# A change to a kernel

A Trainium2 kernel in raw Bass. Each change is traced through the code before it is run; then its result is given, and at the end why.

## The inputs

From the reference program:

~~~python
D_MODEL = 1024
BATCH = 1
SEQ = 512
DEPTH = 1
N_META = 16
N_HEADS = 8
HEAD_DIM = 128
ATTN_WIDTH = N_HEADS * HEAD_DIM
N_IDX_HEADS = 8
IDX_DIM = 64
TOPK_MAX = 256
CONV_WIDTH = D_MODEL
CONV_K = 3
D_FF = ((8 * D_MODEL // 3 + 255) // 256) * 256
Q_BLOCK = 128
EPS = 1e-6
IDX_SCALE = (N_IDX_HEADS ** -0.5) * (IDX_DIM ** -0.5)
_PROJ_SIZES = [ATTN_WIDTH, ATTN_WIDTH, ATTN_WIDTH,
               N_IDX_HEADS * IDX_DIM, IDX_DIM, N_IDX_HEADS,
               CONV_WIDTH, CONV_WIDTH, CONV_WIDTH,
               D_MODEL, D_MODEL]
PROJ_WIDTH = int(sum(_PROJ_SIZES))
PROJ_SPLITS = [int(s) for s in np.cumsum(_PROJ_SIZES)[:-1]]
CHUNK = 64
MIX = D_MODEL
W_LRU = MIX // 2
LRU_BLOCKS = 8
LRU_BW = W_LRU // LRU_BLOCKS
LRU_C = 8.0
CONV_A = 4
SB_HEADS = 4
SB_DH = MIX // 4 // SB_HEADS
SB_W = SB_HEADS * SB_DH
DF_HEADS = 4
DF_DV = MIX // 4 // DF_HEADS
DF_DQK = DF_DV // 2
DF_W = DF_HEADS * DF_DV
D_FF_2 = ((8 * D_MODEL // 3 + 255) // 256) * 256
CONV_FF = 3
def setup_inputs(seed=0):
    out = dict(first_inputs(seed))
    for name, value in second_inputs(seed + 1).items():
        if name != "x":
            out[name + "_2"] = value
    return out
def setup_inputs(seed=0):
    import zlib
    import numpy as np
    out = dict(_drawn_inputs(seed))
    spreads = {}
    factors = {'norm_ffn_g': 3.501,
     'norm1_g_2': 3.212,
     'conv_a_b_2': 8.476,
     'b_rgate_2': 35.903,
     'b_igate_2': 33.338,
     'lam_k1_2': 8.0,
     'subln_g_2': 28.665,
     'norm2_g_2': 11.413,
     'conv_ff_b_2': 23.593,
     'final_g_2': 22.953}
    for name, (base, spread) in spreads.items():
        noise = np.random.default_rng([zlib.crc32(name.encode()), seed]).standard_normal(out[name].shape)
        drawn = base * np.exp(spread * noise) if base else spread * noise
        out[name] = __import__('jax').numpy.asarray(drawn.astype(out[name].dtype))
    for name, factor in factors.items():
        out[name] = (out[name] * factor).astype(out[name].dtype)
    return out
~~~

## The kernel

This version passes the check below. Parts that the changes do not touch are left out, as marked.

~~~python
from contextlib import ExitStack
import numpy as np
import concourse.bass as bass
from concourse import mybir
F32 = mybir.dt.float32
F32R = mybir.dt.float32r
I32 = mybir.dt.int32
ALU = mybir.AluOpType
ACT = mybir.ActivationFunctionType
AX = mybir.AxisListType
P = 128
D = 1024
# ... lines 13 to 21 left out
QB = T // P
# ... lines 23 to 56 left out
    if _owner == "both":
        _n["dve"] += _count // 3
        _n["act"] += _count * 2 // 3
    else:
        _n[_owner] += _count
    _p += _count
PANELS = _p
ORDER = [s[0] for s in STAGES]
SLOTS = 4
FOUR_DEEP = {"co", "ao", "wo", "xa", "dqk"} | {f"{s}{g}" for s in ("gu", "dn", "gv", "ed") for g in range(3)}
TWO_DEEP = ("dv", "ya", "sv", "sqk", "wo2a")
DF_UNITS = [(2 * c + h, b) for c in range(2) for b in range(QB) for h in range(2)]
DF_PAIRS = len(DF_UNITS) // 2
# ... lines 70 to 76 stand in the diff
SBO = [0, 512, 1024, 896]
SBT = sum(SBW)
M2_KC = 6
V_MIX, V_CW, V_FFN, V_FIN, V_N1, V_CAW, V_CAB, V_BR, V_BI, V_LAM, V_N2, V_FIN2, V_ROWS = 0, 8, 32, 40, 48, 56, 72, 76, 80, 84, 88, 96, 104
def two_blocks(nc, x, meta_tokens, norm_mix_g, w_in, w_attn_out, conv_w, w_conv_out, w_out, norm_ffn_g, w_gate,
               w_up, w_down, norm_final_g, norm1_g, w_in_2, conv_a_w, conv_a_b, w_rgate, b_rgate,
               w_igate, b_igate, lru_lambda, lam_q1, lam_k1, lam_q2, lam_k2, subln_g,
               w_out_2, norm2_g, w_ff_up, conv_ff_w, conv_ff_b, w_ff_down, final_g, out):
    with ExitStack() as ctx:
        def sem(name):
            return ctx.enter_context(nc.semaphore(name))
        top = [(nc.sbuf_base + 255) // 256 * 256]
        def region(nbytes):
# ... lines 90 to 92 left out
        def place(reg, name, shape, dt=F32):
            nbytes = int(np.prod(shape[1:])) * 4
            t = nc.alloc_sbuf_tensor_at(name, shape, dt, offset=reg[0])
            reg[0] += (nbytes + 31) // 32 * 32
            assert reg[0] <= reg[1], (name, reg)
            return t
        def again(reg, start):
            return [start, reg[1]]
# ... lines 101 to 106 left out
        WL = place(again(r_weights, w0), "WL", [P, SLOTS, KC, P], F32R)
        ident = solo("ident", [P, P])
        ones = solo("ones", [P, P])
        tri = solo("tri", [P, P])
        unseen = solo("unseen", [P, P])
        nones = solo("nones", [P, P])
        hide = solo("hide", [P, P])
        VEC = solo("VEC", [P, 3, P])
        eps_t = solo("eps_t", [P, 1])
# ... lines 116 to 123 left out
        small = solo("small", [P, 128])
# ... lines 125 to 132 left out
        rb2 = again(r_b, b0)
# ... lines 134 to 136 left out
        rb3 = again(r_b, b0)
        AH = place(rb3, "AH", [P, KC, T], F32R)
        AL = place(rb3, "AL", [P, KC, T], F32R)
        PT2_AT = b0 + 2 * 4 * KC * T
        PT2 = place(again(r_b, PT2_AT), "PT2", [P, 2, T])
        rb4 = again(r_b, b0)
        RP = place(rb4, "RP", [P, 4, T])
        IP = place(rb4, "IP", [P, 4, T])
        TH = place(rb4, "TH", [P, 4, T])
        VT2 = place(again(r_b, b0 + 4 * (KC + 6) * T), "VT2", [P, 2, T])
        r_q = region(4 * KC * T + 64)
        q0 = r_q[0]
        QT = place(r_q, "QT", [P, HEADS, T])
        rq2 = again(r_q, q0)
# ... lines 151 to 156 stand in the diff
        rx2 = again(r_x, x0)
        GB = place(rx2, "GB", [P, KC, T])
        rx3 = again(r_x, x0)
        SQK = place(rx3, "SQK", [P, 4, T])
        DQK = place(rx3, "DQK", [P, 4, T])
        r_u = region(4 * KC * N)
        u0 = r_u[0]
        U = place(r_u, "U", [P, KC, N])
        SQX = place(again(r_u, u0), "SQX", [P, 2, QB, T])
        ru2 = again(r_u, u0)
        H = place(ru2, "H", [P, KC, T])
        r_g = region(4 * KC * T)
        g0 = r_g[0]
        GA = place(r_g, "GA", [P, KC, T])
        rg2 = again(r_g, g0)
# ... lines 172 to 174 left out
        rg3 = again(r_g, g0)
        V2 = place(rg3, "V2", [P, QB, 512])
        GY = place(rg3, "GY", [P, 4, T])
        HG = place(again(r_g, g0), "HG", [P, KC, T])
# ... lines 179 to 181 left out
        rs2 = again(r_s, s0)
        rs3 = again(r_s, s0)
        RF = place(rs3, "RF", [P, T])
        BIAS = place(rs3, "BIAS", [P, 2, T])
        rs2 = again(r_s, s0 + 4 * T)
        WR = place(rs2, "WR", [P, 2, 4, P])
        R = place(rs2, "R", [P, T])
        r_t = region(4 * (4 * T + QB * 256 + 2 * T + 4 * T))
        t0 = r_t[0]
        DG = place(r_t, "DG", [P, N])
        SQM = place(r_t, "SQM", [META, D])
        TM = place(r_t, "TM", [P, KC, META])
        rt2 = again(r_t, t0)
        RL = place(rt2, "RL", [P, 2, N])
        VTT = place(rt2, "VTT", [P, 2, N])
        rt3 = again(r_t, t0)
# ... lines 198 to 200 left out
        QS = place(rt3, "QS", [P, 2, P])
        YS = place(rt3, "YS", [P, 2, P])
        rt4 = again(r_t, t0)
        SG = place(rt4, "SG", [P, 2, T])
        T1 = place(rt4, "T1", [P, 4, T])
        T2 = place(rt4, "T2", [P, 2, T])
        rt9 = again(r_t, t0)
        SQB = place(rt9, "SQB", [P, 2, T])
        SSB = place(rt9, "SSB", [P, T])
        SQ8 = place(again(r_t, t0), "SQ8", [P, KC, T])
        SQT = place(rt4, "SQT", [P, 2, T])
        SS = place(rt4, "SS", [P, T])
        ROOT = place(rt4, "ROOT", [P, T])
# ... lines 214 to 220 stand in the diff
        DISTI = place(rt8, "DISTI", [P, T], I32)
        top[0] = (top[0] + 255) // 256 * 256
        r_a = region(2 * 4 * KC * N)
        a0 = r_a[0]
        X_AT = r_a[1] - 2 * 4 * KC * WIDE + 4 * (WIDE - N)
        assert (X_AT + 4 * META) % 256 == 0 and X_AT >= t0 + 4 * 10 * T
        r_operand = [X_AT, r_a[1] + 4 * (WIDE - N)]
        XH = place(r_operand, "XH", [P, KC, WIDE], F32R)
        XL = place(r_operand, "XL", [P, KC, WIDE], F32R)
        ra2 = again(r_a, a0)
        BH = place(ra2, "BH", [P, KC, T], F32R)
        BL = place(ra2, "BL", [P, KC, T], F32R)
        OUT = place(again(r_a, a0), "OUT", [P, QB, D])
        assert top[0] + 4 * (WIDE - N) <= nc.sbuf_usable_end, top
        PS = ctx.enter_context(nc.psum_tensor("PS", [P, 8, BANK], F32))
        PJ = PS[:, 0:4, :].rearrange("p (s h) n -> p s h n", s=2)
        PX, PB = PS[:, 4:6, :], PS[:, 6:8, :]
        PB6, PB7 = PS[:, 6, :], PS[:, 7, :]
        OUT_BANKS = [PX[:, :, :], PB[:, :, :], PJ[:, 1], PJ[:, 0]]
# ... lines 240 to 245 stand in the diff
        V_TURN = [PS[:, 2, :], PS[:, 3, :], PS[:, 2, :], PS[:, 3, :]]
        DF_S = PS[:, 4:8, :]
        DF_T = [PS[:, 2, :], PS[:, 3, :]]
        OC_TURN = [PS[:, 5, :], PS[:, 6, :]]
        WO2_BANKS = [PS[:, b, :] for b in (3, 6, 4, 7)]
        SUM_SQUARES = PS[:, 5, :]
        SCALED = [PX[:, 0, :], PX[:, 1, :], PB6, PB7]
        PX_flat = PX[:, :, :].rearrange("p a n -> p (a n)")
        h_scratch = nc.dram_tensor("h_scratch", (P, KC, T), F32).ap()
        raw_loaded = [sem(f"raw_loaded{i}") for i in range(SLOTS)]
        w_hi = sem("w_hi")
        w_ready = sem("w_ready")
# ... lines 258 to 292 left out
        qs_ready, qk_done, logits_ready, max_ready = sem("qs_ready"), sem("qk_done"), sem("logits_ready"), sem("max_ready")
        exp_done, rinv_ready, p_turned, pt_ready = sem("exp_done"), sem("rinv_ready"), sem("p_turned"), sem("pt_ready")
        pv_done, ys_ready, y_turned, y_ready = sem("pv_done"), sem("ys_ready"), sem("y_turned"), sem("y_ready")
        v_padded, p_padded = sem("v_padded"), sem("p_padded")
        mixed_ready = sem("mixed_ready")
        tanh_ready, ff_step, conv_base = sem("tanh_ready"), sem("ff_step"), sem("conv_base")
        small_loaded, wr_cleared = sem("small_loaded"), sem("wr_cleared")
        act_step, dve_step = sem("act_step"), sem("dve_step")
        cl_ready, lam_e = sem("cl_ready"), sem("lam_e")
        lam_sum, cl_exp = sem("lam_sum"), sem("cl_exp")
        xc_ready, rg_done, rg_tanh = sem("xc_ready"), sem("rg_done"), sem("rg_tanh")
        lru_a, lru_q, lru_root = sem("lru_a"), sem("lru_q"), sem("lru_root")
        xc_base = sem("xc_base")
# ... lines 306 to 311 stand in the diff
            sem(n) for n in ("df_qk", "df_max", "df_exp", "df_p", "df_turned", "df_pt", "df_pv", "df_o"))
        oc_sq, oc_root, oc_ready, oc_turned = sem("oc_sq"), sem("oc_root"), sem("oc_ready"), sem("oc_turned")
        wo2_out, wo2_free = sem("wo2_out"), sem("wo2_free")
        hg_ready, out_ready_dve = sem("hg_ready"), sem("out_ready_dve")
        out_turned, out_ready, stored = sem("out_turned"), sem("out_ready"), sem("stored")
        block = ctx.enter_context(nc.Block())
        def pick(t, i):
            return t[:, bass.ds(i, 1)].rearrange("p o n -> p (o n)")
        def bank_of(name, i):
            p = FIRST[name] + i
            if name in TWO_DEEP:
                return PJ[:, 0, p % 2, :]
            return PJ[:, p % 2, p % 4 // 2 if name in FOUR_DEEP else 0, :]
# ... lines 325 to 353 left out
        def _(sp):
# ... lines 355 to 360 left out
            def load(slot, src, free):
                if free is not None:
# ... lines 363 to 446 left out
        def _(pool):
# ... lines 448 to 450 left out
            pool.memset(eps_t[:], EPS).then_inc(const_step, 1)
# ... lines 452 to 454 left out
            pool.memset(nones[:], -1.0).then_inc(const_step, 1)
# ... lines 456 to 459 left out
            pool.affine_select(out=tri[:], in_=nones[:], compare_op=ALU.is_ge, fill=0.0, base=0,
# ... lines 461 to 466 left out
            def split(slot, loaded, p, kc):
# ... lines 468 to 471 left out
                nc.gpsimd.tensor_tensor(WL[:, slot, 0:kc], RAW[:, slot, 0:kc], WH[:, slot, 0:kc].bitcast(F32), ALU.subtract).then_inc(w_ready, 1)
# ... lines 473 to 491 left out
        def _(pe):
            mm = nc.tensor.matmul
# ... lines 494 to 497 left out
            def panel(name, i, at, rhs, ready, wide=0, rows=P, kc=KC, ks=None, owner=None, fresh=False):
                s, w_at = slot_of(name, i), weights_of(name, i)
                rh, rl = rhs
                ks = range(kc) if ks is None else ks
                if ks[0] == 0:
                    pe.wait_ge(w_ready, at + (FIRST[name] + 1))
                    who = owner or OWNER[name]
                    if owner is None:
# ... lines 506 to 509 left out
                for k in ks:
                    for n, (w, a) in enumerate(parts):
                        if ready is not None and n == 0 and k == kc - 1:
                            pe.wait_ge(a_hi if ready[0] is a_lo else b_hi, ready[1] + k + 1)
                        elif ready is not None and (n == 0 or n == 2 and k == kc - 1):
                            pe.wait_ge(ready[0], ready[1] + k + 1)
                        st, sp_ = k == 0 and n == 0, k == kc - 1 and n == 2
                        if wide:
                            for h in range(2):
                                into = PX if name == "ki" else PJ[:, s]
                                last = mm(into[0:rows, h, 0:wide], w[:, w_at, k, 0:rows], a[:, k, h * wide:(h + 1) * wide], start=st, stop=sp_)
                        else:
                            last = mm(bank_of(name, i)[0:rows], w[:, w_at, k, 0:rows], a[:, k, :], start=st, stop=sp_)
# ... lines 523 to 581 left out
            def late_sum(name):
                pe.wait_ge(ss_added[name], KC + 2)
                mm(PX[:, 0, 0:T], ones[:], SS[:], start=True, stop=True).then_inc(ss_summed[name], 1)
# ... lines 585 to 595 left out
            for k in range(KC):
# ... lines 597 to 603 left out
                if k == KC - 1:
# ... lines 605 to 607 left out
                    mm(RSTD_MIX, ones[:], DG[:, 0:T], start=True, stop=True).then_inc(mix_turned, 1)
                    mm(RSTD_META, ones[0:META, :], DG[0:META, T:N], start=True, stop=True).then_inc(mix_turned, 1)
# ... lines 610 to 646 left out
            def index_product(n):
# ... lines 648 to 655 left out
                last = mm(dst[:, 0:min(EXT[b], BANK)], lhs, KI[r:r + 64, 0:min(EXT[b], BANK)], start=True, stop=True)
                if EXT[b] > BANK:
                    last = mm(dst[:, BANK:EXT[b]], lhs, KI[r:r + 64, BANK:EXT[b]], start=True, stop=True)
# ... lines 659 to 690 left out
            def qk(i, r, u):
# ... lines 692 to 695 left out
                last = mm(PX[:, 0, 0:min(EXT[b], BANK)], QS[:, u % 2], head[:, 0:min(EXT[b], BANK)], start=True, stop=True)
                if EXT[b] > BANK:
                    last = mm(PX[:, 1, 0:EXT[b] - BANK], QS[:, u % 2], head[:, BANK:EXT[b]], start=True, stop=True)
# ... lines 699 to 706 left out
            def pv(i, r, u):
# ... lines 708 to 711 left out
                for t in range(b + 1):
                    mm(PB7[:, 0:P], PT[:, u % 2, t * P:(t + 1) * P], V[:, t, at], start=t == 0, stop=False)
                mm(PB7[:, 0:P], PT[:, u % 2, 4 * P:5 * P], V[:, b + 1, at],
# ... lines 715 to 748 left out
            def between_sums():
                pe.wait_ge(ss_added["n1"], KC + 2)
                mm(PX[:, 0, 0:T], ones[:], SS[:], start=True, stop=True)
                mm(PX[:, 1, 0:T], ones[:], SSB[:], start=True, stop=True).then_inc(ss_summed["n1"], 1)
# ... lines 753 to 755 left out
            for c in range(COUNT["dqk"]):
# ... lines 757 to 760 left out
                for g in range(2):
                    mm(RGATE[g], WR[:, g, c, :], XC[:, c, :], start=True, stop=True).then_inc(rg_done, 1)
# ... lines 763 to 768 left out
                last.then_inc(v2_turned, 1)
            def sb_logits(c):
                pe.wait_ge(freed["dve"], LETGO["sqk"]["dve"] + 4)
                if c == 0:
                    pe.wait_ge(df_o, len(DF_UNITS))
                    pe.wait_ge(v2_ready, 4)
                    pe.wait_ge(a_lo, M2["df1"])
                else:
                    pe.wait_ge(a_lo, M2["sb1"])
                for i in SB_SEGS:
                    for h in range(2):
                        r = 64 * h
                        last = mm(SB_SET[h][:, SBO[i]:SBO[i] + SBW[i]], SQK[r:r + 64, 2 + c, i * P:(i + 1) * P], SQK[r:r + 64, c, i * P:T],
# ... lines 782 to 794 stand in the diff
                    for h in range(2):
                        r, n = 64 * h, 2 * c + h
                        last = mm(SB_SET[h][r:r + 64, i * P:T], V2[:, i, n * 64:(n + 1) * 64], SBX[:, h, SBO[i]:SBO[i] + SBW[i]],
                                  start=i == 0, stop=True, skip_group_check=True)
                        if i == QB - 1:
                            last.then_inc(sb_pv, 1)
            def df_scores(d):
                n, b = DF_UNITS[2 * d]
                if d == 0:
                    pe.wait_ge(freed["dve"], LETGO["dv"]["dve"])
                    pe.wait_ge(rg_tanh, 8)
                else:
                    pe.wait_ge(df_max, 4 * d)
                for m in range(4):
                    r = 32 * m
                    last = mm(DF_S[:, m, 0:(b + 1) * P], DQK[r:r + 32, n // 2, b * P:(b + 1) * P], DQK[r:r + 32, 2 + n // 2, 0:(b + 1) * P],
# ... lines 811 to 824 left out
            def df_out(u):
                n, b = DF_UNITS[u]
                pe.wait_ge(df_pt, u + 1)
                for t in range(b + 1):
                    last = mm(DF_T[u % 2][:, 0:64], PT2[:, u % 2, t * P:(t + 1) * P], V2[:, t, 256 + n * 64:256 + (n + 1) * 64],
                              start=t == 0, stop=t == b)
                last.then_inc(df_pv, 1)
            done = 0
            def projection_chunks(upto):
                for s in range(done, upto):
# ... lines 835 to 842 left out
            done = projection_chunks(3)
            df_scores(1)
            done = projection_chunks(5)
            turn_values(1)
            done = projection_chunks(DF_UPTO[0])
            for d in range(1, DF_PAIRS + 1):
# ... lines 849 to 852 left out
                done = projection_chunks(done + DF_BETWEEN)
                df_out(2 * d - 2)
                df_out(2 * d - 1)
                if d in (DF_PAIRS - 2, DF_PAIRS - 1):
                    done = projection_chunks(DF_UPTO[d] - 2)
                    turn_values(2 + d - (DF_PAIRS - 2))
                done = projection_chunks(DF_UPTO[d])
# ... lines 860 to 864 left out
            def last_rows(j, b, k):
# ... lines 866 to 868 left out
                for n, (w, a) in enumerate(((WH, AH), (WH, AL), (WL, AH))):
                    last = mm(WO2_BANKS[b], w[:, s, 4 * k + b, :], a[:, M2_KC + k, :], start=k == 0 and n == 0, stop=k == 1 and n == 2)
                if k == 1:
                    last.then_inc(panel_done if b == 3 else wo2_out, 1)
            done = projection_chunks(DF_UPTO[-1] + 8)
            turn_out(0)
            turn_out(1)
            done = projection_chunks(len(BESIDE_DF) * KC)
            pe.wait_ge(a_lo, M2["lru"])
            done = 0
            def output_chunks(upto):
                for s in range(done, upto):
                    panel("wo2a", s // M2_KC, s // M2_KC, a_t, None, kc=M2_KC, ks=[s % M2_KC])
                return upto
            done = output_chunks(SB_UPTO["start"])
# ... lines 884 to 891 stand in the diff
            for j in range(COUNT["wo2b"]):
                pe.wait_ge(w_ready, FIRST["wo2b"] + j + 1)
                if j == 0:
                    for b in range(4):
                        last_rows(0, b, 0)
                    pe.wait_ge(a_lo, M2["sb3"])
                    for b in range(4):
                        last_rows(0, b, 1)
                else:
                    for b in range(4):
                        for k in range(2):
                            last_rows(1, b, k)
            for g, (c0, n) in enumerate(GROUPS):
# ... lines 905 to 909 left out
            def totals(squares, first):
                for b in range(QB):
                    last = mm(TOTALS[:, b:b + 1], squares[:, b * P:(b + 1) * P], ones[:, 0:1], start=first and b == 0, stop=not first,
                              skip_group_check=True)
# ... lines 914 to 931 left out
        def _(act):
# ... lines 933 to 938 left out
            go(small[:, 127:128], eps_t[:], ACT.Sqrt)
# ... lines 940 to 942 left out
            def residual_rows(k):
                act.wait_ge(xt_done, k + 1)
                go(H0[:, k], ROWS_T[k], ACT.Copy).then_inc(h0_ready, 1)
            def high(k):
                act.wait_ge(mix_normed, k + 1)
                go(XH[:, k, META:N], NORMED[k % 2], ACT.Copy).then_inc(a_hi, 1)
            for h in range(2):
# ... lines 950 to 952 left out
                if h == 0:
                    act.wait_ge(gain_turned, 1)
                    go(VEC[:, 0, V_MIX:V_MIX + KC], EARLY[:, P:P + KC], ACT.Copy).then_inc(gain_ready, 1)
                    residual_rows(0)
            act.wait_ge(sq_total, 1)
            go(small[:, 79:84], small[:, 74:79], ACT.Sqrt, bias=eps_t[:], scale=1.0 / D).then_inc(root_ready, 1)
            residual_rows(1)
            act.wait_ge(rstd_mix, 1)
            for t in range(2, QB):
                go(DG[:, t * P:(t + 1) * P], ident[:], ACT.Copy, scale=small[:, 84 + t:85 + t]).then_inc(dg_act, 1)
            for k in range(2, 6):
                residual_rows(k)
            high(0)
            act.wait_ge(meta_normed, 1)
            go(XH[:, :, 0:META], META_NORMED, ACT.Copy).then_inc(meta_hi, 1)
            residual_rows(6)
            high(1)
            residual_rows(7)
            for k in range(2, KC):
                high(k)
# ... lines 973 to 979 left out
            go(cols(KI[0:64, :], N), PX[0:64, :, 0:HALF], ACT.Copy).then_inc(ki_ready, 1)
            go(cols(WIT[64:72, :], N), PX[64:72, :, 0:HALF], ACT.Copy).then_inc(freed["act"], 1)
            act.wait_ge(ki_ready, 1)
            act.dma_start(KI[64:128, :], KI[0:64, :]).then_inc(ki_twin, 16)
            def copies(name, dst, wide=False):
                with act.Fori(0, COUNT[name] // 2) as i:
                    for j in range(2):
                        s = slot_of(name, j)
                        after(name, i * 2 + j)
                        if wide:
                            go(cols(dst(i * 2 + j), N), PJ[:, s, :, 0:HALF], ACT.Copy).then_inc(freed["act"], 1)
                        else:
                            go(dst(i * 2 + j), PJ[:, s, 0, :], ACT.Copy).then_inc(freed["act"], 1)
            copies("qi", lambda c: pick(QI, c))
            act.wait_ge(vec_done, 1)
            go(VEC[:, 0, KC:V_ROWS], PB7[:, KC:V_ROWS], ACT.Copy)
            for t in (1, 2):
                last = go(VEC[:, t, 0:4 * FFC], PB7[:, t * P:t * P + 4 * FFC], ACT.Copy)
            last.then_inc(vec_ready, 1)
            for c in range(COUNT["q"]):
# ... lines 1000 to 1007 left out
                go(QT[:, c], PJ[:, slot_of("q", c), 0, :], ACT.Copy).then_inc(freed["act"], 1)
            copies("k", lambda c: pick(KT, c), wide=True)
            def v_copy(par, c):
                after("v", c)
                go(cols(VTT[:, par, :], N), PJ[:, slot_of("v", par), :, 0:HALF], ACT.Copy).then_inc(freed["act"], 1)
            def v_values(c):
                act.wait_ge(v_turned, c + 1)
                at = bass.ds(c * P, P)
                go(V[:, 0:4, at], PX[:, 0, :].rearrange("p (t d) -> p t d", t=4), ACT.Copy)
                go(V[0:META, 4, at], PX[0:META, 1, 0:P], ACT.Copy).then_inc(v_ready, 1)
# ... lines 1018 to 1028 left out
            go(small[:, 4:8], small[:, 0:4], ACT.Exp, scale=-1.0).then_inc(cl_exp, 1)
            act.wait_ge(lam_sum, 1)
            go(small[:, 42:44], small[:, 40:42], ACT.Exp).then_inc(lam_e, 1)
            with act.Fori(0, COUNT["cu"] // 2) as i:
                for j in range(2):
                    after("cu", i * 2 + j)
                    go(conv_cols(i * 2 + j), PJ[:, slot_of("cu", j), :, 0:CONV_HALF], ACT.Copy).then_inc(freed["act"], 1)
# ... lines 1036 to 1039 left out
            def gate_turns(i, last=False):
                def stage_q(u):
# ... lines 1042 to 1045 left out
                    go(QS[:, u % 2], QT[:, bass.ds(i * 2 + j, 1), b * P:(b + 1) * P].rearrange("p o n -> p (o n)"),
                       ACT.Copy, scale=ATT_SCALE).then_inc(qs_ready, 1)
                stage_q(0)
                stage_q(1)
                for s in range(NU + 4):
# ... lines 1051 to 1055 left out
                    if 0 <= s - 3 < NU:
# ... lines 1057 to 1059 left out
                        go(QT[:, bass.ds(i * 2 + units[u][0], 1), units[u][1] * P:(units[u][1] + 1) * P].rearrange("p o n -> p (o n)"),
                           TURNED_Y[:, 0:P], ACT.Copy).then_inc(y_ready, 1)
                    if 0 <= s - 1 < NU:
# ... lines 1063 to 1065 left out
                        go(PT[:, u % 2, 0:(b + 1) * P], PB6[:, 0:(b + 1) * P], ACT.Copy)
                        go(PT[0:META, u % 2, 4 * P:5 * P], TAIL_P[0:META, 0:P], ACT.Copy).then_inc(pt_ready, 1)
                    if s < NU:
                        b = units[s][1]
                        act.wait_ge(max_ready, i * NU + (s + 1))
                        go(LT[:, s % 2, 0:EXT[b]], LT[:, s % 2, 0:EXT[b]], ACT.Exp, bias=NMX[:, s % 2:s % 2 + 1],
# ... lines 1072 to 1074 left out
                    if last and s in (NU, NU + 1):
                        act.wait_ge(qk_done, HEADS * QB)
                        act.wait_ge(freed["dve"], LETGO["co"]["dve"])
                        for k in halves()[s - NU]:
                            go(AH[:, k], U[:, k, META:N], ACT.Copy).then_inc(a_hi, 1)
# ... lines 1080 to 1084 left out
            for k in range(KC):
                go(BH[:, k], QT[:, k], ACT.Copy).then_inc(b_hi, 1)
# ... lines 1087 to 1091 left out
            with act.Fori(0, 4) as i:
                for j in range(2):
                    act.wait_ge(mixed_ready, i * 2 + (j + 1))
                    go(pick(AH, i * 2 + j), pick(GB, i * 2 + j), ACT.Copy).then_inc(a_hi, 1)
            def feed(norm_name, stage_name, gain, dst, hi, per=1):
                with act.Fori(0, KC // 2) as i:
                    for j in range(2):
# ... lines 1099 to 1103 left out
                        if dst is not None:
# ... lines 1105 to 1109 left out
            def root(name):
                act.wait_ge(ss_summed[name], 1)
                go(ROOT[:], PX[:, 0, 0:T], ACT.Sqrt, bias=eps_t[:], scale=1.0 / D).then_inc(rt_ready[name], 1)
            feed("ffn", "wo", V_FFN, BH, b_hi)
            root("ffn")
            for g, (c0, n) in enumerate(GROUPS):
                name = f"gu{g}"
                with act.Fori(0, n // 2) as i:
                    for j in range(2):
# ... lines 1119 to 1123 left out
                        go(pick(AH, q), T2[:, j], ACT.Copy).then_inc(a_hi, 1)
# ... lines 1125 to 1136 left out
            go(RF[:], PX[:, 0, 0:T], ACT.Sqrt, bias=eps_t[:], scale=1.0 / D).then_inc(rt_ready["n1"], 1)
            def values(j):
                act.wait_ge(v2_turned, j + 1)
                c0 = (256, 256 + P, 0, P)[j]
                go(V2[:, :, c0:c0 + P], V_TURN[j].rearrange("p (t d) -> p t d", t=QB), ACT.Copy).then_inc(v2_ready, 1)
            def df_exp_of(u):
                E = (DF_UNITS[u][1] + 1) * P
                for m in range(2):
# ... lines 1145 to 1147 left out
                    go(l, l, ACT.Exp, bias=small[:, 48 + at:49 + at], scale=-1.0, accum_out=small[:, 56 + at:57 + at]).then_inc(df_exp, 1)
            def df_turned_copy(u):
                E = (DF_UNITS[u][1] + 1) * P
                act.wait_ge(df_turned, u + 1)
                go(PT2[:, u % 2, 0:E], DF_T[u % 2][:, 0:E], ACT.Copy).then_inc(df_pt, 1)
# ... lines 1153 to 1162 left out
            def decays(c):
# ... lines 1164 to 1170 left out
                go(RP[:, c], RP[:, c], ACT.Exp, bias=small[:, 16 + c:17 + c], scale=small[:, 16 + c:17 + c]).then_inc(lru_a, 1)
# ... lines 1172 to 1178 left out
            for c in range(4):
                decays(c)
            act.wait_ge(lru_q, 4)
            go(TH[:], TH[:], ACT.Sqrt, scale=0.25).then_inc(lru_root, 1)
            def sb_decline(n):
                act.wait_ge(z_masked, 2 * n + 2)
                if n >= 2:
                    act.wait_ge(sb_pv, n - 1)
                x = SBX[:, n % 2]
                go(x, SB_SET[n % 2], ACT.Abs).then_inc(act_step, 1)
                act.wait_ge(act_step, 2 * n + 1)
                go(x, x, ACT.Exp, scale=-1.0).then_inc(act_step, 1)
            def sb_log(n):
# ... lines 1192 to 1197 stand in the diff
            def sb_hi(n):
                r, c = 64 * (n % 2), n // 2
                act.wait_ge(sb_pv, n + 1)
                go(AH[r:r + 64, 6 + c], SB_SET[n % 2][r:r + 64, 0:T], ACT.Copy).then_inc(a_hi, 1)
            values(0)
            df_exp_of(0)
            df_exp_of(1)
            values(1)
            for d in range(1, DF_PAIRS + 1):
                if d < DF_PAIRS:
                    df_exp_of(2 * d)
                    df_exp_of(2 * d + 1)
                if d >= DF_PAIRS - 1:
# ... lines 1211 to 1213 left out
                if d == DF_PAIRS:
                    go(small[:, 33:34], eps_t[:], ACT.Sqrt)
                df_result(2 * d - 2)
                df_result(2 * d - 1)
                if d in (3, 5):
                    gelu_square(d // 2 - 1)
                if d in (5, 7):
                    h = d // 2 - 2
                    act.wait_ge(gelu_in, h + 1)
                    go(GY[:, 2 * h:2 * h + 2], GY[:, 2 * h:2 * h + 2], ACT.Tanh, scale=GELU_C).then_inc(gelu_t, 1)
            act.wait_ge(oc_sq, len(DF_UNITS))
            go(small[:, 80:96], small[:, 64:80], ACT.Sqrt, bias=eps_t[:], scale=1.0 / 64).then_inc(oc_root, 1)
            act.wait_ge(outa_ready, 1)
            go(AH[:, 0:4], XC[:], ACT.Copy).then_inc(a_hi, 1)
# ... lines 1228 to 1238 stand in the diff
                    sb_hi(n)
            for o in range(KC):
                if o < 6:
                    act.wait_ge(wo2_free, o + 1)
                else:
                    act.wait_ge(freed["dve"], LETGO["wo2b"]["dve"] + o - 5)
                go(BH[:, o], H[:, o], ACT.Identity, bias=zero_t[:], scale=VEC[:, 0, V_N2 + o:V_N2 + o + 1]).then_inc(b_hi, 1)
                go(SQ8[:, o] if o else SUM_SQUARES, H[:, o], ACT.Square).then_inc(sq_ready["n2"], 1)
            root("n2")
            go(small[:, 46:47], eps_t[:], ACT.Tanh)
            for g, (c0, n) in enumerate(GROUPS):
                name = f"gv{g}"
                with act.Fori(0, n // 2) as i:
                    for j in range(2):
# ... lines 1253 to 1264 left out
                        go(pick(AH, q), SCALED[2 * j + 1], ACT.Copy).then_inc(a_hi, 1)
            go(small[:, 47:48], eps_t[:], ACT.Sqrt)
            feed("fin2", "ed2", None, None, None)
            act.wait_ge(ss_summed["fin2"], 1)
            go(small[:, 112:116], TOTALS, ACT.Sqrt, bias=eps_t[:], scale=1.0 / D).then_inc(rt_ready["fin2"], 1)
            act.wait_ge(rstd_ready["fin2"], 1)
            for b in range(QB):
                act.wait_ge(out_turned, b + 1)
                go(OUT[:, b, 0:T], OUT_BANKS[b][:, 0], ACT.Copy, scale=small[:, 116 + b:117 + b]).then_inc(out_ready, 1)
        @block.vector
        def _(dve):
            ts, tt, stt = nc.vector.tensor_scalar, nc.vector.tensor_tensor, nc.vector.scalar_tensor_tensor
# ... lines 1277 to 1279 left out
            def step(ins):
                ins.then_inc(dve_step, 1)
                steps[0] += 1
# ... lines 1283 to 1285 left out
            step(nc.vector.tensor_copy(DIST[:], DISTI[:]))
            settled()
            step(stt(out=DIST[:], in0=DIST[:], scalar=-1.0, in1=DIST[:], op0=ALU.mult, op1=ALU.max))
            step(nc.vector.memset(small[:, 64:74], 0.0))
# ... lines 1290 to 1307 left out
            ts(DG[0:META, T:N], EYE[0:META, 0:META], small[0:META, 88:89], None, ALU.mult).then_inc(dg_dve, 1)
            for t in range(2):
                ts(DG[:, t * P:(t + 1) * P], EYE, small[:, 84 + t:85 + t], None, ALU.mult).then_inc(dg_dve, 1)
            dve.wait_ge(mix_turned, 1)
            for k in range(KC + 1):
# ... lines 1313 to 1322 left out
                elif k == 1:
                    dve.wait_ge(meta_hi, 1)
                    tt(XL[:, :, 0:META], META_NORMED, XH[:, :, 0:META].bitcast(F32), ALU.subtract).then_inc(meta_lo, 1)
                if k >= 1:
                    dve.wait_ge(a_hi, A_USE["mix"] + k)
                    tt(XL[:, k - 1, META:N], NORMED[(k - 1) % 2], XH[:, k - 1, META:N].bitcast(F32), ALU.subtract).then_inc(a_lo, 1)
# ... lines 1329 to 1333 left out
            ts(WQ[:].rearrange("p b h -> p (b h)"), PB6[:, 0:QB * IDX_HEADS], IDX_SCALE, None, ALU.mult).then_inc(wq_ready, 1)
            dve.wait_ge(wq_ready, 1)
            for b in range(QB):
                sc = S[:, b, PADS:PADS + EXT[b]]
                for h in range(IDX_HEADS):
                    n = b * IDX_HEADS + h
                    dve.wait_ge(relu_done, n + 1)
                    if h == 0:
                        ts(sc, RL[:, n % 2, 0:EXT[b]], WQ[:, b, h:h + 1], None, ALU.mult).then_inc(score_step, 1)
# ... lines 1343 to 1362 left out
            for b in range(QB):
                m = S[:, b, PADS:PADS + EXT[b]]
                ts(m, m, TAKEN / 1.5, HIDDEN, ALU.is_gt, ALU.mult).then_inc(mask_ready, 1)
# ... lines 1366 to 1370 left out
            step(tt(GF1[:], VEC[:, 0, V_FIN:V_FIN + KC], VEC[:, 0, V_N1:V_N1 + KC], ALU.mult))
# ... lines 1372 to 1374 left out
            step(tt(LAMV[:, 0, :], LAMV[:, 0, :], LAMV[:, 1, :], ALU.mult))
            step(tt(LAMV[:, 2, :], LAMV[:, 2, :], LAMV[:, 3, :], ALU.mult))
# ... lines 1377 to 1380 left out
            step(ts(q, e, 2.0, None, ALU.add))
            settled()
            step(nc.vector.reciprocal(z, q))
            settled()
            step(tt(z, z, e, ALU.mult))
            settled()
            step(tt(z2, z, z, ALU.mult))
            settled()
            step(ts(q, z2, 1.0 / 15, None, ALU.mult))
            for m in (13, 11, 9, 7, 5, 3):
                settled()
                step(stt(out=q, in0=q, scalar=1.0 / m, in1=z2, op0=ALU.add, op1=ALU.mult))
            settled()
            step(stt(out=q, in0=q, scalar=1.0, in1=z, op0=ALU.add, op1=ALU.mult))
            step(ts(small[:, 12:16], lam, -1.0, 0.0, ALU.mult, ALU.max))
            settled()
            step(stt(out=q, in0=q, scalar=2.0, in1=small[:, 12:16], op0=ALU.mult, op1=ALU.add))
            settled()
            step(ts(small[:, 16:20], q, -4.0, None, ALU.mult))
            step(ts(small[:, 20:24], q, 4.0, None, ALU.mult))
            step(ts(small[:, 24:28], VEC[:, 0, V_BR:V_BR + 4], 0.5, None, ALU.mult))
            step(ts(small[:, 28:32], VEC[:, 0, V_BI:V_BI + 4], 0.5, None, ALU.mult))
            step(ts(GSUB[:], GSUB[:], 1.0 - LAM_INIT, None, ALU.mult))
            dve.wait_ge(lam_e, 1)
            step(tt(small[:, 44:45], small[:, 43:44], small[:, 42:43], ALU.subtract))
            settled()
            step(ts(small[:, 44:45], small[:, 44:45], LAM_INIT, None, ALU.subtract))
# ... lines 1408 to 1410 left out
            def conv(i, j, first=False):
# ... lines 1412 to 1418 left out
                ts(CT[:, j], seen(2), tap(2), None, ALU.mult).then_inc(conv_step, 1)
# ... lines 1420 to 1437 left out
            def gate_turns(i, last=False):
                for s in range(NU + 2):
# ... lines 1440 to 1449 left out
                    if 0 <= s - 2 < NU:
# ... lines 1451 to 1453 left out
                        ts(YS[:, u % 2], PB7[:, 0:P], RINV[:, u % 4:u % 4 + 1], None, ALU.mult).then_inc(ys_ready, 1)
# ... lines 1455 to 1468 left out
            for k in range(KC):
                dve.wait_ge(a_hi, A_USE["conv"] + k + 1)
                tt(AL[:, k], U[:, k, META:N], AH[:, k].bitcast(F32), ALU.subtract).then_inc(a_lo, 1)
            for k in range(KC):
                dve.wait_ge(b_hi, B_USE["y"] + k + 1)
                tt(BL[:, k], QT[:, k], BH[:, k].bitcast(F32), ALU.subtract).then_inc(b_lo, 1)
            dve.wait_ge(b_lo, B_USE["y"] + KC)
            nc.vector.memset(WR[:], 0.0).then_inc(wr_cleared, 1)
            step(nc.vector.memset(XA[:, :, 0:3], 0.0))
# ... lines 1478 to 1482 left out
            with dve.Fori(0, 2) as i:
                for j in range(4):
# ... lines 1485 to 1491 left out
                    tt(pick(AL, c), gb,
                       pick(AH, c).bitcast(F32), ALU.subtract).then_inc(a_lo, 1)
# ... lines 1494 to 1496 left out
            def feed(norm_name, c, j, gain, hi_dst, lo_dst, hi, lo, use):
                dve.wait_ge(hi, c + (use + 1))
                stt(out=pick(lo_dst, c), in0=pick(H, c), scalar=VEC[:, 0, bass.ds(c + gain, 1)], in1=pick(hi_dst, c).bitcast(F32),
                    op0=ALU.mult, op1=ALU.subtract).then_inc(lo, 1)
# ... lines 1501 to 1503 left out
            def residual(name, scale, to=None):
                if to:
                    begin(to[0])
                with dve.Fori(0, COUNT[name] // 4) as i:
                    for j in range(4):
# ... lines 1509 to 1511 left out
                        if to:
                            feed(to[0], i * 4 + j, j % 2, *to[1:])
# ... lines 1514 to 1520 left out
            for g, (c0, n) in enumerate(GROUPS):
                name = f"gu{g}"
                with dve.Fori(0, n // 2) as i:
                    for j in range(2):
# ... lines 1525 to 1538 left out
                        tt(pick(AL, q), T2[:, j], pick(AH, q).bitcast(F32), ALU.subtract).then_inc(a_lo, 1)
# ... lines 1540 to 1543 left out
            step(nc.vector.memset(PB7, 0.0))
            settled()
            nc.vector.memset(PB6, 0.0).then_inc(ss_added["n1"], 1)
            for c in range(KC):
# ... lines 1548 to 1551 left out
                stt(out=BL[:, c], in0=h, scalar=GF1[:, c:c + 1], in1=BH[:, c].bitcast(F32),
                    op0=ALU.mult, op1=ALU.subtract).then_inc(b_lo, 1)
# ... lines 1554 to 1558 left out
            step(ts(R[:], PX[:, 0, 0:T], EPS, None, ALU.mult))
# ... lines 1560 to 1567 left out
            def df_bias(c):
                for h in range(2):
                    step(ts(BIAS[:, h], DIST[:], -SLOPES[2 * c + h] / DF_SCALE, None, ALU.mult))
                settled()
                for h in range(2):
                    step(nc.vector.memset(BIAS[0:64, h, T - 64:T], HIDDEN))
# ... lines 1574 to 1583 left out
            def df_combine(v):
# ... lines 1585 to 1593 left out
                step(nc.vector.reciprocal(small[:, 120 + at:122 + at], small[:, 56 + at:58 + at]))
                settled()
                step(ts(ratio, r2, small[:, 44:45], s1, ALU.mult, ALU.mult))
                settled()
                stt(out=l1, in0=l2, scalar=ratio, in1=l1, op0=ALU.mult, op1=ALU.add).then_inc(df_p, 1)
            def conv_a(c):
# ... lines 1600 to 1602 left out
                for t in (2, 1, 0):
                    ins = stt(out=XC[:, c], in0=XA[:, c, t:T + t], scalar=tap(t), in1=XC[:, c], op0=ALU.mult, op1=ALU.add)
                    if t:
                        step(ins)
# ... lines 1607 to 1613 left out
            def decay(c):
                dve.wait_ge(lru_a, 3 * c + 3)
                stt(out=TH[:, c], in0=A2[:, c % 2], scalar=1.0, in1=TH[:, c], op0=ALU.add, op1=ALU.mult).then_inc(lru_q, 1)
                step(stt(out=IP[:, c], in0=IP[:, c], scalar=1.0, in1=XC[:, c], op0=ALU.add, op1=ALU.mult))
            def rescale(c):
                step(stt(out=H[:, c], in0=H[:, c], scalar=VEC[:, 0, V_FIN + c:V_FIN + c + 1], in1=RF[:], op0=ALU.mult, op1=ALU.mult))
            def scan(c):
                step(nc.vector.tensor_tensor_scan(XC[:, c], RP[:, c], IP[:, c], 0.0, ALU.mult, ALU.add))
            def sb_mask(n):
                b = SB_AT[n % 2]
                dve.wait_ge(z_done, n + 1)
                own = PS[:, b:b + 3, 0:P]
                tt(own, own, unseen[:].unsqueeze(1).to_broadcast([P, 3, P]), ALU.add).then_inc(z_masked, 1)
                tt(PS[:, b + 1, 3 * P:4 * P], PS[:, b + 1, 3 * P:4 * P], unseen[:], ALU.add).then_inc(z_masked, 1)
            def sb_softplus(n):
# ... lines 1629 to 1634 stand in the diff
                tt(AL[r:r + 64, 6 + c], SB_SET[n % 2][r:r + 64, 0:T], AH[r:r + 64, 6 + c].bitcast(F32), ALU.subtract).then_inc(a_lo, 1)
            scaled("xa", 0, XA[:, 0, 3:T + 3])
            scaled("xa", 1, XA[:, 1, 3:T + 3])
            conv_a(0)
            scaled("xa", 2, XA[:, 2, 3:T + 3])
            scaled("xa", 3, XA[:, 3, 3:T + 3])
            conv_a(1)
            scaled("dqk", 0, DQK[:, 0])
            conv_a(2)
            dve.wait_ge(rt_ready["n1"], 2)
            step(nc.vector.reciprocal(RF[:], RF[:]))
            scaled("dqk", 1, DQK[:, 1])
            conv_a(3)
# ... lines 1648 to 1656 left out
            step(tt(IP[:], IP[:], TH[:], ALU.mult))
# ... lines 1658 to 1691 left out
            step(stt(out=GY[:], in0=GY[:], scalar=1.0, in1=YA[:], op0=ALU.add, op1=ALU.mult))
# ... lines 1693 to 1697 left out
            step(nc.vector.reciprocal(small[:, 96:112], small[:, 80:96]))
            settled()
            rstd = small[:, 96:112].rearrange("p (b n) -> p b n", b=QB)
            for c in range(2):
                oc = OC[:, :, c * P:(c + 1) * P].rearrange("p b (n d) -> p b n d", n=2)
                tt(oc, oc, rstd[:, :, 2 * c:2 * c + 2].unsqueeze(3).to_broadcast([P, QB, 2, 64]), ALU.mult).then_inc(oc_ready, 1)
            dve.wait_ge(a_hi, M2["lru"])
            tt(AL[:, 0:4], XC[:], AH[:, 0:4].bitcast(F32), ALU.subtract).then_inc(a_lo, 1)
            for c in range(2):
                dve.wait_ge(a_hi, M2[f"df{c}"])
                stt(out=AL[:, 4 + c], in0=OC_TURN[c], scalar=GSUB[:], in1=AH[:, 4 + c].bitcast(F32),
                    op0=ALU.mult, op1=ALU.subtract).then_inc(a_lo, 1)
            for i in range(out_of, len(BESIDE_DF)):
                beside(i)
# ... lines 1712 to 1717 stand in the diff
                for i in range(4 * c, 4 * c + 4):
                    rescale(i)
                settled()
                mixed_rows(4 * c)
# ... lines 1722 to 1727 stand in the diff
                mixed_rows(4 * c + 3)
            def last_residual(o):
                if o % 4 == 3:
                    after("wo2b", o // 4)
                else:
                    dve.wait_ge(wo2_out, 3 * (o // 4) + o % 4 + 1)
                tt(H[:, o], WO2_BANKS[o % 4], H[:, o], ALU.add).then_inc(wo2_free if o < 6 else freed["dve"], 1)
            for o in range(2):
                last_residual(o)
            for o in range(KC):
                dve.wait_ge(b_hi, B_USE["n2"] + o + 1)
                stt(out=BL[:, o], in0=H[:, o], scalar=VEC[:, 0, V_N2 + o:V_N2 + o + 1], in1=BH[:, o].bitcast(F32),
                    op0=ALU.mult, op1=ALU.subtract).then_inc(b_lo, 1)
# ... lines 1741 to 1748 left out
            for g, (c0, n) in enumerate(GROUPS):
                name = f"gv{g}"
                with dve.Fori(0, n // 2) as i:
                    for j in range(2):
# ... lines 1753 to 1764 left out
                        def low_part(j):
                            dve.wait_ge(a_hi, i * 2 + (j + A_USE[f"ff{g}"] + 1))
                            tt(pick(AL, i * 2 + j), SCALED[2 * j + 1], pick(AH, i * 2 + j).bitcast(F32), ALU.subtract).then_inc(a_lo, 1)
# ... lines 1768 to 1784 left out
            for c in range(KC):
# ... lines 1786 to 1788 left out
                ts(HG[:, c], H[:, c], VEC[:, 0, V_FIN2 + c:V_FIN2 + c + 1], None, ALU.mult).then_inc(hg_ready, 1)
# ... lines 1790 to 1796 left out
            for b in range(QB):
                dve.wait_ge(out_turned, b + 1)
                ts(OUT[:, b, T:D], OUT_BANKS[b][:, 1], small[:, 116 + b:117 + b], None, ALU.mult).then_inc(out_ready_dve, 1)
# ... lines 1800 to 1816 left out
~~~

## The check

Each version is built for the chip and then run in the instruction-level simulator with its race detector on. The run must end, and the outputs must be finite and agree with the reference within bounds. A version can fail by a data race, a semaphore race, a deadlock, NaN or inf, wrong values, a read of memory that it has not written, or a refusal by the build. The simulator fills memory that was never written with NaN and refuses most reads of bytes that still belong to an earlier tile.

## Change 1, to the kernel above

~~~diff
--- before.py
+++ after.py
@@ -70,7 +70,7 @@
 DF_UPTO = [8, 16, 25, 31, 37, 44, 53, 58, 62]
 DF_BETWEEN = 2
 BESIDE_DF = [("ya", c) for c in range(4)] + [("sv", c) for c in range(2)] + [("sqk", c) for c in range(4)]
-SB_UPTO = {"start": 2, "logits0": 18, "tails0": 19, "tails1": 22, "out0": 26, "logits1": 42, "tails2": 43, "tails3": 46, "out1": 48}
+SB_UPTO = {"start": 2, "logits0": 15, "high0": 16, "tails0": 17, "tails1": 20, "out0": 24, "logits1": 38, "high1": 39, "tails2": 40, "tails3": 43, "out1": 48}
 EXT = [META + P * (b + 1) for b in range(QB)]
 SBW = [T - P * i for i in range(QB)]
 SB_SEGS = (0, 1, 3, 2)
@@ -151,6 +151,9 @@
         XA = place(rq2, "XA", [P, 4, T + 3])
         YA = place(rq2, "YA", [P, 4, T])
         L = [place(again(r_q, q0), "L0", [P, 2, 2, T]), place(again(r_b, b0 + 4 * 8 * T), "L1", [P, 2, 2, T])]
+        rq3 = again(r_q, q0)
+        SBH = place(rq3, "SBH", [P, 2, P + SBT], F32R)
+        TRI = place(rq3, "TRI", [P, 2, P], F32R)
         r_x = region(4 * KC * N)
         x0 = r_x[0]
         H0 = place(r_x, "H0", [P, KC, T])
@@ -214,7 +217,10 @@
         rt5 = again(r_t, t0)
         XC = place(rt5, "XC", [P, 4, T])
         OC = place(rt5, "OC", [P, QB, 256])
-        SBX = place(rt5, "SBX", [P, 2, SBT])
+        SBX_AT = rt5[0]
+        SBX0 = place(rt5, "SBX0", [P, 2, P + SBT])
+        SBL = place(again(r_t, SBX_AT), "SBL", [P, 2, P + SBT], F32R)
+        SBX = SBX0[:, :, P:P + SBT]
         OSQ = place(rt5, "OSQ", [P, 2, 64])
         A2 = place(again(r_t, t0 + 4 * 10 * T), "A2", [P, 2, T])
         rt8 = again(r_t, t0 + 4 * 10 * T)
@@ -240,6 +246,10 @@
         TOTALS = PS[:, 0, 0:QB]
         INDEX_BANKS = [PX[:, :, :].rearrange("p a n -> p (a n)"), PB[:, :, :].rearrange("p a n -> p (a n)")]
         TURNED_Y, TAIL_P = PJ[:, 0, 1, :], PJ[:, 1, 1, :]
+        def spaced(t, n, j):
+            if j == QB - 1:
+                return t[:, n].rearrange("p (k c) -> p k c", c=P)[:, 0:1 + SBO[j] // P + 1:1 + SBO[j] // P]
+            return t[:, n, P + SBO[j]:P + SBO[j] + SBW[j]]
         SB_AT = (5, 2)
         SB_SET = [PS[:, b:b + 3, :].rearrange("p a n -> p (a n)")[:, 0:SBT] for b in SB_AT]
         RGATE = [PS[:, 4, :], PS[:, 5, :]]
@@ -306,6 +316,7 @@
         v2_turned, v2_ready = sem("v2_turned"), sem("v2_ready")
         gelu_sq, gelu_in, gelu_t = sem("gelu_sq"), sem("gelu_in"), sem("gelu_t")
         outa_ready = sem("outa_ready")
+        sb_h, sb_l = sem("sb_h"), sem("sb_l")
         z_done, z_masked, sb_ln, sb_soft, tail_done, sb_w, sb_pv = (
             sem(n) for n in ("z_done", "z_masked", "sb_ln", "sb_soft", "tail_done", "sb_w", "sb_pv"))
         df_qk, df_max, df_exp, df_p, df_turned, df_pt, df_pv, df_o = (
@@ -782,13 +793,15 @@
                                   start=i != 3, stop=True, skip_group_check=True)
                         if i == SB_SEGS[-1]:
                             last.then_inc(z_done, 1)
-            def sb_tails(n):
-                pe.wait_ge(sb_soft, n + 1)
+            def sb_tails(n, part):
+                pe.wait_ge(sb_h if part is SBH else sb_l, n + 1)
                 for i in SB_SEGS:
                     for j in range(i, QB):
-                        last = mm(SB_SET[n % 2][:, SBO[i] + (j - i) * P:SBO[i] + SBW[i]], tri[:] if j == i else nones[:],
-                                  SBX[:, n % 2, SBO[j]:SBO[j] + SBW[j]], start=False, stop=True, skip_group_check=True)
-                last.then_inc(tail_done, 1)
+                        to = SBO[i] + SBW[i]
+                        last = mm(SB_SET[n % 2][:, to - max(SBW[j], 2 * P):to], TRI[:, 0 if j == i else 1], spaced(part, n % 2, j),
+                                  start=False, stop=True, skip_group_check=True)
+                if part is SBL:
+                    last.then_inc(tail_done, 1)
             def sb_out(c):
                 pe.wait_ge(sb_w, 2 * c + 2)
                 for i in range(QB):
@@ -884,8 +897,11 @@
             for c in range(2):
                 sb_logits(c)
                 done = output_chunks(SB_UPTO[f"logits{c}"])
+                sb_tails(2 * c, SBH)
+                sb_tails(2 * c + 1, SBH)
+                done = output_chunks(SB_UPTO[f"high{c}"])
                 for n in (2 * c, 2 * c + 1):
-                    sb_tails(n)
+                    sb_tails(n, SBL)
                     done = output_chunks(SB_UPTO[f"tails{n}"])
                 sb_out(c)
                 done = output_chunks(SB_UPTO[f"out{c}"])
@@ -1192,6 +1208,9 @@
                 x = SBX[:, n % 2]
                 act.wait_ge(act_step, 2 * n + 2)
                 go(x, x, ACT.Ln, bias=ones[:, 0:1]).then_inc(sb_ln, 1)
+            def sb_high(n):
+                act.wait_ge(sb_soft, n + 1)
+                go(SBH[:, n % 2, P:P + SBT], SBX[:, n % 2], ACT.Copy).then_inc(sb_h, 1)
             def sb_weights(n):
                 act.wait_ge(tail_done, n + 1)
                 go(SBX[:, n % 2], SB_SET[n % 2], ACT.Exp).then_inc(sb_w, 1)
@@ -1228,11 +1247,14 @@
             for c in range(2):
                 act.wait_ge(oc_turned, c + 1)
                 go(AH[:, 4 + c], OC_TURN[c], ACT.Identity, bias=zero_t[:], scale=GSUB[:]).then_inc(a_hi, 1)
+            go(small[:, 34:35], eps_t[:], ACT.Exp)
             for c in range(2):
                 for n in (2 * c, 2 * c + 1):
                     sb_decline(n)
                 for n in (2 * c, 2 * c + 1):
                     sb_log(n)
+                for n in (2 * c, 2 * c + 1):
+                    sb_high(n)
                 for n in (2 * c, 2 * c + 1):
                     sb_weights(n)
                 for n in (2 * c, 2 * c + 1):
@@ -1629,6 +1651,9 @@
                 x = SBX[:, n % 2]
                 dve.wait_ge(sb_ln, n + 1)
                 stt(out=x, in0=SB_SET[n % 2], scalar=0.0, in1=x, op0=ALU.max, op1=ALU.add).then_inc(sb_soft, 1)
+            def sb_low(n):
+                dve.wait_ge(sb_h, n + 1)
+                tt(SBL[:, n % 2, P:P + SBT], SBX[:, n % 2], SBH[:, n % 2, P:P + SBT].bitcast(F32), ALU.subtract).then_inc(sb_l, 1)
             def sb_lo(n):
                 r, c = 64 * (n % 2), n // 2
                 dve.wait_ge(a_hi, M2[f"sb{n}"])
@@ -1712,6 +1737,10 @@
             def mixed_rows(i):
                 after("wo2a", i)
                 tt(H[:, i], bank_of("wo2a", i), H[:, i], ALU.add).then_inc(freed["dve"], 1)
+            step(nc.vector.memset(SBH[:, :, 0:P].bitcast(F32), 0.0))
+            step(nc.vector.memset(SBX0[:, :, 0:P], 0.0))
+            step(ts(TRI[:, 0], tri[:], 1.0, None, ALU.mult))
+            step(ts(TRI[:, 1], nones[:], 1.0, None, ALU.mult))
             for c in range(2):
                 sb_mask(2 * c)
                 sb_mask(2 * c + 1)
@@ -1722,6 +1751,8 @@
                 mixed_rows(4 * c + 1)
                 sb_softplus(2 * c)
                 sb_softplus(2 * c + 1)
+                sb_low(2 * c)
+                sb_low(2 * c + 1)
                 mixed_rows(4 * c + 2)
                 sb_lo(2 * c)
                 sb_lo(2 * c + 1)
~~~

### Trace

1. Hunks in order.
 - `SB_UPTO` gets smaller chunk targets and the new keys `high0`, `high1`.
 - `SBH` [P,2,P+SBT] and `TRI` [P,2,P], both F32R, are placed at q0.
 - `SBX0` gains a 128-column pad, `SBL` is an F32R alias at the same address, `SBX` is a slice, and `OSQ` moves.
 - `spaced` picks rhs blocks.
 - Semaphores `sb_h` and `sb_l` are new.
 - `sb_tails` takes a part and widens its outputs.
 - The PE loop runs high tails, then low tails.
 - ACT gains `sb_high` and an Exp into `small[:,34:35]`.
 - DVE gains `sb_low`, two pad memsets and two TRI copies.

2. Space. SBT = 512+384+256+128 = 1280. `SBH` takes 2*1408*4 = 11264 bytes and `TRI` 1024, so 12288 of r_q's 16448. In r_t, XC takes 8192 and OC 4096, giving SBX_AT = t0+12288. SBX0 adds 11264, reaching 23552, and OSQ adds 512, reaching 24064. The region is 4*(2048+1024+1024+2048) = 24576. Both fit.

3. Does SBH or TRI land on live bytes? XA occupies q0..8256, YA 8256..16448, L0 q0..8192. YA's last printed reader is `stt(out=GY[:]..., in1=YA[:])` on DVE, earlier in the same queue, with later dependent work and waits before the memset. XA is read by `conv_a`, also long before. L0 holds the DF scores. DVE reads `small[:, 80:96]`, which ACT writes after `act.wait_ge(oc_sq, len(DF_UNITS))`, at the end of the DF units. PE's transposes of L precede each `df_pv`. The wait on `oc_root` is in unprinted lines 1693 to 1697. A later printed wait, `a_hi` at M2["df0"], also follows that ACT Sqrt in program order, through `oc_turned`. No reader remains.

4. Does the longer SBX0 or the moved OSQ hit something? A2 is t0+20480..24576. It already overlapped OSQ at 22528 before and overlaps it at 23552 now. ACT passes `act.wait_ge(lru_q, 4)` before DF work, and `lru_q` is incremented by the DVE op that reads A2, so A2 is dead. ROOT at 22528..24576 now shares 1024 bytes with SBX0[1]. It is written by `root("n2")`, after H updates that need the wo2b panels, `a_lo` M2["sb3"] and so all of `sb_pv`. XH may reach below a0, but it is the first block's operand.

5. Geometry of `spaced`. For j=3 the slice is 0:9:8 over eleven blocks, so blocks 0 and 8. Block 8 starts at column 1024 = 128+896, which is segment 3; block 0 is the pad. Other j give P+SBO[j], width SBW[j].
 - i=0: j=0 writes 0..512, j=1 writes 128..512, j=2 writes 256..512, j=3 writes 256..512 as zeros, then segment 3.
 - i=1, to=896: j=1 writes 512..896, j=2 640..896, j=3 640..896.
 - i=3, to=1024: 768..1024. Its first half is the end of segment 1.
 - i=2, to=1280: j=2 and j=3 both write 1024..1280.
 Could i=3 spoil segment 1? It adds the zero pad times TRI, hence 0. All outputs stay in one bank (0..512, 512..1024, 1024..1280). The has_written bits are set by the logits: segment 1 starts the bank, segment 3 uses start=False. The Trainium skill, on PSUM, says ScalarE and VectorE writes leave those bits alone, so the mask keeps them set and zeros are added rather than written. Values match the old placement.

6. The rhs is [P,2,128] and the output [P,256], both 256 elements. One 3-D access pattern is encodable. The Trainium skill does not say whether a builder insists on equal ranks.

7. Who writes each byte before its read? The pads of SBH and SBX0 come from the memsets, TRI from `ts(TRI[:, 0], tri[:], 1.0...)` and nones. All are `step`s, and the loop's `settled()` after `rescale` waits on them before `sb_softplus` raises `sb_soft`. ACT waits on `sb_soft`, PE on `sb_h`. That chain orders the pads and TRI before PE. SBH's body is the 1280-column Copy; SBL's body is the subtract.

8. Could the in-place subtract race? `sb_low` waits for `sb_h` n+1, raised by ACT's finished read of SBX; that wait also covers DVE's own earlier write, since ACT had waited for `sb_soft`. The write goes to the same element that is read, so no shifted overlap. PE reads SBL after `sb_l` n+1, and `sb_weights` overwrites SBX only after `tail_done` n+1. In round c=1, `sb_high(2)` overwrites SBH[0], but ACT has passed `tail_done` 1, and PE's matmuls complete in order, with high tails before low. `sb_weights` writes SBX only, leaving pads zero.

9. PSUM conflicts. High tails of n=0 write banks 5..7 after `sb_soft` 1, so DVE's read is over; at that time DVE may read n=1's banks 2..4. For n=1 PE waits `sb_h` 2. `mixed_rows` reads banks 0 and 1. ACT's Abs reads ended before `act_step`. No shared bank is left unordered.

10. Deadlock over chunk counts, six chunks a panel. DVE reaches `sb_softplus(0)` only after `mixed_rows(0)` and `(1)`, needing chunk 12; `logits0` gives 15. Panel 2 starts at chunk 12 with the bank of panel 0, freed by `mixed_rows(0)`. Panel 3 starts at 18 in tails1 (20), needing `mixed_rows(1)`. `sb_lo(1)` follows `mixed_rows(2)`, needing 18; `out0` gives 24 before `sb_logits(1)`. In round 1, softplus needs chunk 36 and `logits1` gives 38; panel 6 at 36 needs `mixed_rows(4)` (chunk 30). `tails3` at 43 starts panel 7, which needs `mixed_rows(5)`; `mixed_rows(6)` needs 42. `out1` ends at 48. Low tails need `sb_l`, which needs only `sb_h`. No cycle.

11. Semaphores. `sb_h` has one producer, ACT; `sb_l` one, DVE; `tail_done` is raised once per n, only for SBL. Each count reaches 4 in order.

12. Precision and legality. Hi plus lo against exact 0 and -1 weights keeps the sum close to fp32. Both operands are F32R. Pads are zeroed as F32, and zero is the same in either format; whether a builder demands an F32R producer is not stated by the Trainium skill. `small[:,34:35]` meets no printed use.

13. Forecast: a pass is likely. The riskiest access is the zero-padded block for j=3, reaching into segment 1 for i=3; `step(nc.vector.memset(SBX0[:, :, 0:P], 0.0))` and its SBH twin, ordered by `settled()`, close it. A build refusal over the F32R pads or the 3-D rhs is the remaining doubt.

Verdict before the run: it passes the check (chance of passing: 79 in 100).

### Result

The version read memory that it had not written, or went out of bounds.

~~~text
RuntimeError: Attempt to read data for sbuf tensor SBL_132 (id: 89) accessed memory that's potentially conflicting with
  - SBX0_131 (line 95, 
~~~

## Trying a fix

The message, cut after "line 95,", refuses a read through `SBL_132` of bytes that still belong to `SBX0_131`. Both are placed at `SBX_AT`. `sb_low` writes only `SBL[:, n % 2, P:P + SBT]`, so the 1280-column body changes to `SBL`. The 128-column pad is written only by `step(nc.vector.memset(SBX0[:, :, 0:P], 0.0))`, the added line that sets the fault off. In the low tails `spaced(part, n % 2, j)` for j=3 takes blocks 0 and 8, and block 0 is that pad. Its zeros are in place and ordered; only the tensor through which they were written is wrong. The pad has to be written through `SBL`. The `SBH` pad already goes through `SBH`, and body reads through `SBX` follow writes through `SBX`, so no other printed place needs mending.

~~~diff
--- before.py
+++ after.py
@@ -1739,5 +1739,5 @@
                 tt(H[:, i], bank_of("wo2a", i), H[:, i], ALU.add).then_inc(freed["dve"], 1)
             step(nc.vector.memset(SBH[:, :, 0:P].bitcast(F32), 0.0))
-            step(nc.vector.memset(SBX0[:, :, 0:P], 0.0))
+            step(nc.vector.memset(SBL[:, :, 0:P].bitcast(F32), 0.0))
             step(ts(TRI[:, 0], tri[:], 1.0, None, ALU.mult))
             step(ts(TRI[:, 1], nones[:], 1.0, None, ALU.mult))
~~~

The memset keeps its address, size, queue place and `step`, so no count or space total moves. Pad and body then both belong to `SBL` at every low-tail read. The `SBX` writes start at column P and leave the pad alone in both rounds. The bitcast form is the one already used for `SBH`. What could remain is a second fault hidden after the first low tail, such as in round c=1 or in the compared values. Chance of passing: 88 in 100.

The patched version passed the check.

The pass confirms that with the pad written through `SBL` no refused read is left, and that no second fault showed. It says nothing of a chip, where the patched version was not run. The patch only quiets the check: the memset still puts zeros in the same bytes, from the same place in the DVE queue, so the program does the same as before. It gives up nothing, and no other printed place needs the same mend.

## Why change 1 failed

The deciding rule comes from the task's check: most reads are refused while their bytes still belong to an earlier tensor. For two tensors placed over one another, most reads, the low tails' matmul here among them, need the last write of every byte read to be made under the name that is read. Other tensors of `r_t` already lay over parts of `SBX` before the change, but the printed stick-breaking code wrote and read these bytes under the one name `SBX`. By the code only the checker objects: the zeros were in place, and `settled()` and the semaphores ordered them before PE. A chip run was not made.

The trace in hindsight. Step 7 went wrong. It asked who writes each byte and answered "The pads of SBH and SBX0 come from the memsets", then for `SBL` only "SBL's body is the subtract". It never asked under which name the pad of `SBL` is written, although step 5 had found that "block 0 is the pad" and `SBL` is `part` in the low tails. Address and value were taken as enough; the name was not followed.

`SBH` needed no such care, because its memset, its copy and its reads all use one name.

Step 13 then offered the `SBX0` memset as the line that closes the risk, when it is the line at fault. The doubts it kept, about the F32R pads and the 3-D rhs, did not matter: the patched version has both and passed. The geometry of step 5 and the order of step 7 hold.

To carry over. When a change places a second tensor over another's bytes, list for every slice read under the new name the write made under that same name, pad columns included. For most reads, a write of the right value through the other name does not satisfy this checker.
